# A change to a kernel

A Trainium2 kernel in raw Bass. Each change is traced through the code before it is run; then its result is given, and at the end why.

## The inputs

From the reference program:

~~~python
D_MODEL = 1024
BATCH = 1
SEQ = 512
DEPTH = 2
DEC_BATCH = 8
DEC_SEQ = 4
PAST_LEN = 256
PAGE_SIZE = 128
HEAD_DIM = 64
N_HEADS_A = 6
N_KV_A = 2
N_HEADS_B = 6
N_IDX_HEADS = 4
IDX_DIM = 64
TOPK_MAX = 256
POOL_WINDOWS = (2, 4, 8, 16)
N_POOL_GROUPS = 4
POOL_GROUP_DIM = 64
POOL_STATE = 15
WIDTH_A = N_HEADS_A * HEAD_DIM
WIDTH_KV_A = N_KV_A * HEAD_DIM
WIDTH_B = N_HEADS_B * HEAD_DIM
WIDTH_C = N_POOL_GROUPS * POOL_GROUP_DIM
MIX_WIDTH = WIDTH_A + WIDTH_B + WIDTH_C
IN_SPLITS = (WIDTH_A, WIDTH_KV_A, WIDTH_KV_A, N_IDX_HEADS * IDX_DIM, IDX_DIM, N_IDX_HEADS, WIDTH_B, WIDTH_B, WIDTH_B, WIDTH_C)
IN_WIDTH = sum(IN_SPLITS)
D_FF = 2816
CONV_WIDTH = 3
PLE_DIM = 256
ROPE_THETA = 10000.0
Q_BLOCK = 128
EPS = 1e-6
kernel_name = 'hybrid_dsa_stickbreak_pool_decoder_step'
~~~

The reference program's inputs, by name, type and shape:

~~~text
x_prompt: float32 [1, 512, 1024]
x_sample: float32 [8, 4, 1024]
cache_a_k: float32 [2, 20, 128, 2, 64]
cache_a_v: float32 [2, 20, 128, 2, 64]
cache_idx_k: float32 [2, 20, 128, 64]
cache_b_k: float32 [2, 20, 128, 6, 64]
cache_b_v: float32 [2, 20, 128, 6, 64]
state_pool: float32 [2, 8, 15, 256]
state_conv: float32 [2, 8, 2, 2816]
page_table: int32 [8, 2]
p_prompt: float32 [2, 1, 512, 256]
p_sample: float32 [2, 8, 4, 256]
g_attn: float32 [2, 1024]
w_in: float32 [2, 1024, 2372]
g_q_a: float32 [2, 64]
g_k_a: float32 [2, 64]
w_pool: float32 [2, 4, 64, 64]
pool_scale: float32 [2, 256]
w_out: float32 [2, 1024, 1024]
g_ffn: float32 [2, 1024]
w_up: float32 [2, 1024, 5632]
conv_w: float32 [2, 3, 2816]
conv_b: float32 [2, 2816]
w_down: float32 [2, 2816, 1024]
g_ple: float32 [2, 1024]
w_ple_gate: float32 [2, 1024, 1024]
w_ple_proj: float32 [2, 256, 1024]
~~~

## The kernel

This version passes the check below. Parts that the changes do not touch are left out, as marked.

~~~python
from contextlib import ExitStack
import concourse.bass as bass
import numpy as np
from concourse import mybir
F32 = mybir.dt.float32
F32R = mybir.dt.float32r
BF16 = mybir.dt.bfloat16
I32 = mybir.dt.int32
ALU = mybir.AluOpType
ACT = mybir.ActivationFunctionType
AX = mybir.AxisListType
P = 128
D = 1024
KD = D // P
LAYERS = 2
TP = 512
# ... lines 17 to 19 left out
T = TP + TS
# ... lines 21 to 25 left out
HD = 64
DFF = 2816
# ... lines 28 to 35 left out
U_IN, U_U, U_OUT, U_UP, U_DOWN, U_PROJ, U_GATE = 0, 20, 22, 30, 74, 98, 100
# ... lines 37 to 40 left out
MASKED = -3.0e38
TAKEN = -3.4e38
CUT = -3.2e38
PADDED = -3.1e38
# ... lines 45 to 50 stand in the diff
ACT_STEPS, DVE_STEPS = 30, 221
D_COS, D_SIN, D_MA, D_MB, D_BB = 0, 320, 640, 928, 1120
ND = 1152
V_ATTN, V_FFN, V_PLE, V_CW, V_CB, V_PS = 0, 8, 16, 24, 90, 112
NV = 114
F_QA, F_KA, F_QI, F_KI, F_QB, F_KB = 0, 3, 4, 6, 7, 10
CH_BLOCKS = [(F_QA, 4), (F_QI, 3), (F_QB, 3), (F_KB, 3)]
def shape_constants():
# ... lines 59 to 67 left out
    for m in range(2):
        for half in range(2):
# ... lines 70 to 92 left out
class Steps:
    def __init__(self, layer, per_layer):
        self.n, self.base = 0, layer * per_layer
    def step(self):
        self.n += 1
        return 1
    def value(self, n=None):
        return self.base + (self.n if n is None else n)
def build(nc, t_in, t_out):
    ctx = ExitStack()
    with ctx:
        def sb(name, shape, dt=F32, where=None):
            return (where or ctx).enter_context(nc.sbuf_tensor(name, shape, dt))
        hT = sb("hT", [P, KD, T])
        aH = sb("aH", [P, KD, T], F32R)
        aL = sb("aL", [P, KD, T], F32R)
# ... lines 109 to 119 left out
        att = ExitStack()
        featT = sb("featT", [P, 13, T], F32, att)
        V = sb("V", [P, TILES, 512], F32, att)
        dcon = sb("dcon", [P, ND], F32, att)
        wi = sb("wi", [P, TILES, 4], F32, att)
        part = ExitStack()
# ... lines 126 to 134 stand in the diff
        first16 = sb("first16", [P, 16], F32, part)
        u_c = sb("u_c", [P, 2, NB * 15], F32, part)
        pw = [sb(f"pw{i}", [P, 15 + TP + NB * 19], F32, part) for i in range(2)]
        pooled = sb("pooled", [P, 2, T], F32, part)
        w_pool = sb("w_pool", [P, 2, HD], F32, part)
        pst_tok = sb("pst_tok", [P, 2 * P], F32, part)
        u_tok = sb("u_tok", [P, 512], F32, part)
        stage = ExitStack()
# ... lines 143 to 147 left out
        hstat = sb("hstat", [P, TILES, 8], F32, stage)
        stage.close()
        stick = ExitStack()
        LW = 1280
# ... lines 152 to 157 stand in the diff
        KT = sb("KT", [P, 2, 640], F32, dec)
        VP = sb("VP", [P, NPAGES, 512], F32, dec)
        qim = sb("qim", [HD, NB, P], F32, dec)
        qam = sb("qam", [P, NB, 96], F32, dec)
# ... lines 162 to 175 left out
        dec.close()
# ... lines 177 to 201 left out
        ps = ctx.enter_context(nc.psum_tensor("ps", [P, 8, 512], F32))
# ... lines 203 to 223 left out
        ak_out, ix_out, bk_out, kv_out = sg("ak_out", 80), sg("ix_out", 80), sg("bk_out", 80), sg("kv_out", 160)
# ... lines 225 to 227 left out
        uo_tr, uo_ev, uo_out = sg("uo_tr", 1), sg("uo_ev", 1), sg("uo_out", 32)
        pooled_ok, y_mm, y_hi, y_lo = sg("pooled_ok", 2), sg("y_mm", 2), sg("y_hi", 2), sg("y_lo", 2)
        b_z, b_min, b_ln, b_max, b_diag = sg("b_z", 6), sg("b_min", 24), sg("b_ln", 24), sg("b_max", 24), sg("b_diag", 24)
        b_tri, b_exp, b_o, b_hi, b_lo = sg("b_tri", 6), sg("b_exp", 24), sg("b_o", 6), sg("b_hi", 6), sg("b_lo", 6)
        i_mm, i_relu, i_sc, i_diag, sel_ok = sg("i_mm", 12), sg("i_relu", 12), sg("i_sc", 12), sg("i_diag", 3), sg("sel_ok", 3)
        q_mm, q_max, q_exp, q_norm = sg("q_mm", 24), sg("q_max", 24), sg("q_exp", 24), sg("q_norm", 24)
        pt_mm, pt_ev, o_mm, o_hi, o_lo = sg("pt_mm", 24), sg("pt_ev", 24), sg("o_mm", 8), sg("o_hi", 8), sg("o_lo", 8)
# ... lines 235 to 249 left out
        dve_step, act_step = sg("dve_step", 0), sg("act_step", 0)
        held = sg("held", 0)
        ident = con[:, C_ID:C_ID + P]
        ntri, nones, mean = con[:, C_NTRI:C_NTRI + P], con[:, C_NONE:C_NONE + P], con[:, C_ONE:C_ONE + P]
        eps, one = con[:, C_EPS:C_EPS + 1], con[:, C_1:C_1 + 1]
        id_bf, bb_bf, ba_bf = con_bf[:, 0, :], con_bf[:, 1, :], con_bf[:, 2, :]
        def hold(eng):
            eng.sem_inc(held, 1)
        DOWN_BANK = [0, 4, 6, 4]
# ... lines 259 to 264 stand in the diff
        def halves(ap2):
            return ap2.rearrange("p (h n) -> p h n", h=2)
        def psh(b):
            return ps[:, b:b + 2, 0:HALF]
# ... lines 269 to 281 left out
        BN = [TP - P * i for i in range(4)]
        BOFF = [0, 512, 896, 1152]
        BPS = [(0, 0), (1, 0), (2, 0), (1, 384)]
        def bz(h, i, c0=0, n=None):
            b, o = BPS[i]
            n = BN[i] - c0 if n is None else n
            return ps[:, 3 * (h % 2) + b, o + c0:o + c0 + n]
        block = ctx.enter_context(nc.Block())
        @block.sync
        def _(sp):
# ... lines 292 to 296 left out
            with sp.Fori(0, LAYERS) as l:
                L = bass.ds(l, 1)
                def at(s, n):
                    return l * per_layer[s.name] + n
                def load_unit(u, i=0, per_turn=0):
# ... lines 302 to 318 left out
                    elif u < U_DOWN:
                        f2, val = (u - U_UP) // 2, (u - U_UP) % 2
                        cols = bass.ds(i * (P * per_turn // 2) + (f2 * P + val * DFF), P)
                        src = [(k8, t_in["w_up"][L, :, cols].rearrange("o (k p) n -> p (o k) n", p=P))]
                    elif u < U_PROJ:
                        m, part_ = divmod(u - U_DOWN, 3)
                        nk = DOWN_K[part_]
                        cols = bass.ds(i * (P * per_turn // 3) + m * P, P)
# ... lines 327 to 331 left out
                    else:
                        cols = slice(P * (u - U_GATE), P * (u - U_GATE) + P)
                        src = [(k8, t_in["w_ple_gate"][L, :, cols].rearrange("o (k p) n -> p (o k) n", p=P))]
# ... lines 335 to 347 left out
                sp.dma_start(gains[:, 0, :], t_in["g_q_a"][L, :].rearrange("o d -> (o d)").partition_broadcast(P)).then_inc(lay_ld, 16)
                sp.dma_start(gains[:, 1, :], t_in["g_k_a"][L, :].rearrange("o d -> (o d)").partition_broadcast(P)).then_inc(lay_ld, 16)
                for m in range(2):
                    sp.dma_start(w_pool[:, m, :], t_in["w_pool"][L, 2 * m:2 * m + 2].rearrange("o h c d -> (o h c) d")).then_inc(lay_ld, 16)
# ... lines 352 to 362 stand in the diff
                    for name, inner, to, landed in parts:
                        sp.dma_start(to, t_in[name][L, bass.ds(r, 1)].rearrange(f"o a p {inner} -> (o a p) {'(n d)' if inner == 'n d' else 'd'}")).then_inc(landed, 16)
                for pg in range(NPAGES + 3):
                    if pg < NPAGES:
                        if pg >= 3:
                            sp.wait_ge(kt_mm, at(kt_mm, pg - 2))
                            hold(sp)
# ... lines 370 to 375 stand in the diff
                sp.wait_ge(d_hi, at(d_hi, 2))
                hold(sp)
                sp.wait_ge(d_lo, at(d_lo, 2))
# ... lines 379 to 408 left out
        def _(pool):
            with pool.Fori(0, LAYERS) as l:
                L = bass.ds(l, 1)
                def at(s, n):
                    return l * per_layer[s.name] + n
# ... lines 414 to 433 left out
                def causal(t):
                    pool.wait_ge(i_sc, at(i_sc, 4 * t))
                    hold(pool)
                    blk = score[:, (t - 1) % 2, P * t:P * t + P]
                    pool.affine_select(out=blk, in_=blk, compare_op=ALU.is_ge, fill=MASKED, base=0,
                                       pattern=[[-1, P]], channel_multiplier=1).then_inc(i_diag, 1)
                for t in range(TILES):
                    pool.wait_ge(plain_ok, at(plain_ok, 5 + t + 1))
                    hold(pool)
                    store("b_k", t, "n d", r_tok[:, t, 0:384], bk_out)
                causal(1)
# ... lines 445 to 448 left out
                causal(2)
                pool.wait_ge(uo_ev, at(uo_ev, 1))
                hold(pool)
                pool.dma_start(t_out["pool_s"][L].rearrange("o b r c -> (o b r) c"), u_tok[0:NB * 15, 0:256]).then_inc(uo_out, 16)
                pool.dma_start(t_out["pool_p"][L, 0].rearrange("o r c -> (o r) c"), u_tok[0:15, 256:512]).then_inc(uo_out, 16)
                def diag(h):
                    for i in range(4):
                        pool.wait_ge(b_max, at(b_max, 4 * h + i + 1))
# ... lines 457 to 465 stand in the diff
                pool.wait_ge(y_hi, at(y_hi, 2))
                hold(pool)
                pool.wait_ge(y_lo, at(y_lo, 2))
                hold(pool)
                pool.wait_ge(uo_out, at(uo_out, 32))
# ... lines 471 to 502 left out
        def _(act):
            with act.Fori(0, LAYERS) as l:
                steps = Steps(l, ACT_STEPS)
                def at(s, n):
                    return l * per_layer[s.name] + n
                def copy(out, in_, scale=1.0):
                    return act.activation(out, in_, ACT.Copy, scale=scale)
                def split(u, i=0, per_turn=0):
# ... lines 511 to 513 left out
                    cols = unit_cols(u)
# ... lines 515 to 522 left out
                def inverse(out, mean_sq, scale=1.0):
                    act.activation(out, mean_sq, ACT.Ln, bias=eps, scale=scale).then_inc(act_step, steps.step())
                    act.wait_ge(act_step, steps.value())
# ... lines 526 to 529 left out
                def normed_hi(i, k0=0, k1=KD):
                    for k in range(k0, k1):
                        act.wait_ge(a_t, at(a_t, 8 * i + k + 1))
                        copy(aH[:, k, :], a_tmp[:, k % 2, :]).then_inc(a_hi, 1)
                act.wait_ge(vec_tr, at(vec_tr, 1))
                copy(vecT[:, :], ps[:, 0, 0:NV]).then_inc(vec_ev, 1)
# ... lines 536 to 541 left out
                def relu(t, e0, e1):
                    for e in range(e0, e1):
                        n = 4 * (t - 1) + e
                        act.wait_ge(i_mm, at(i_mm, n + 1))
                        if n >= 2:
                            act.wait_ge(i_sc, at(i_sc, n - 1))
                        act.activation(relu_s[:, n % 2, 0:P * (t + 1)], ps[:, 7, 0:P * (t + 1)], ACT.Relu,
                                       scale=0.125).then_inc(i_relu, 1)
                for c in range(5):
                    for j in range(4):
# ... lines 552 to 554 left out
                        if c >= 1:
                            for t in range(TILES):
# ... lines 557 to 563 left out
                                copy(out, in_, 0.125 if c == 3 else 1.0).then_inc(t_ev, 1)
# ... lines 565 to 569 left out
                    for t in range(TILES):
# ... lines 571 to 576 left out
                        if c == 0:
                            copy(x_tok[0:n, t, :], src).then_inc(p_ev, 1)
                        elif c == 1:
                            act.wait_ge(rope_ok, at(rope_ok, t + 1))
                            copy(V[0:n, t, 0:128], src[:, 0:128])
                            copy(x_tok[0:n, t, 0:324], src[:, 128:452]).then_inc(p_ev, 1)
                        elif c == 2:
                            act.wait_ge(t_mm, at(t_mm, 5 + t + 1))
                            act.wait_ge(ix_out, at(ix_out, 5 * 16))
                            copy(r_tok[0:n, t, 0:384], src[:, 0:384]).then_inc(plain_ok, 1)
                        elif c == 3:
                            act.wait_ge(t_mm, at(t_mm, 10 + t + 1))
                            copy(r_tok[0:n, t, 0:384], src[:, 0:384]).then_inc(plain_ok, 1)
                        else:
                            copy(V[0:n, t, 128:512], src[:, 0:384]).then_inc(p_ev, 1)
# ... lines 592 to 596 left out
                for m in range(2):
                    ins = copy(u_s[:, m, :, 0:15], ps[:, 7, 128 * m:128 * m + 120].rearrange("p (b r) -> p b r", r=15))
                ins.then_inc(ph_ev, 1)
                for m in range(2):
                    act.wait_ge(w_used, at(w_used, U_U + m + SPLIT + 1))
                    b = U_BANK[m]
                    copy(u_p[:, m, 15:15 + HALF], ps[:, b[0], 0:HALF])
                    copy(u_p[:, m, 15 + HALF:15 + TP], ps[:, b[1], 0:TP - HALF])
                    copy(u_s[:, m, :, 15:19], ps[:, b[1], TP - HALF:HALF].rearrange("p (b s) -> p b s", s=NS)).then_inc(u_ev, 1)
                    split(U_U + m + 2)
                def softplus(h):
                    first = steps.n
                    for i in range(4):
                        blk = Lb[:, h % 2, BOFF[i]:BOFF[i] + BN[i]]
                        act.wait_ge(b_min, at(b_min, 4 * h + i + 1))
                        act.activation(blk, blk, ACT.Exp).then_inc(act_step, steps.step())
                    for i in range(4):
# ... lines 614 to 622 stand in the diff
                        act.wait_ge(b_o, at(b_o, h))
                    for i in range(4):
                        act.activation(Ab[:, BOFF[i]:BOFF[i] + BN[i]], bz(h, i), ACT.Exp).then_inc(b_exp, 1)
                    if h + 2 < 6:
                        softplus(h + 2)
# ... lines 628 to 659 stand in the diff
                for pg in range(NPAGES):
                    act.wait_ge(kt_mm, at(kt_mm, pg + 1))
                    if pg == 0:
                        act.wait_ge(y_lo, at(y_lo, 2))
                    if pg >= 2:
                        act.wait_ge(kq_mm, at(kq_mm, pg - 1))
                    copy(KT[0:HD, pg % 2, 512:640], ps[0:HD, 7 - 3 * (pg % 2), 0:128])
                    copy(KT[:, pg % 2, 0:512], ps[:, 5 + pg % 2, :]).then_inc(kt_ev, 1)
                act.wait_ge(d_new, at(d_new, 1))
                act.activation(rel_d[:, :], ps[:, 0, 0:KEYS_S], ACT.Relu, scale=0.125).then_inc(d_relu, 1)
                act.wait_ge(d_min, at(d_min, 1))
                act.activation(L_d[:, :], L_d[:, :], ACT.Exp).then_inc(act_step, steps.step())
                act.activation(L_n[:, :], L_n[:, :], ACT.Exp).then_inc(act_step, steps.step())
                act.wait_ge(act_step, steps.value())
                act.activation(L_d[:, :], L_d[:, :], ACT.Ln, bias=one)
                act.activation(L_n[:, :], L_n[:, :], ACT.Ln, bias=con[0:TS, C_1:C_1 + 1]).then_inc(d_ln, 1)
                act.wait_ge(d_tri, at(d_tri, 1))
                act.activation(A_d[:, :], ps[:, 3, 0:384], ACT.Exp)
                act.activation(A_n[:, :], ps[0:TS, 4, 0:192], ACT.Exp).then_inc(d_A, 1)
                for n in range(2):
                    act.wait_ge(d_max, at(d_max, n + 1))
                    act.activation(P_d[:, n, :], ps[0:96, 1 + n, 0:KEYS_S], ACT.Exp, bias=st_d[:, n, 1:2], scale=0.125,
                                   accum_out=st_d[:, n, 2:3]).then_inc(d_exp, 1)
# ... lines 683 to 688 left out
                for n in range(2):
                    copy(aH[:, 3 * n:3 * n + 3, TP:T], ps[:, 3 * n, 0:96].rearrange("p (j q) -> p j q", q=TS)).then_inc(d_hi, 1)
# ... lines 691 to 695 left out
                copy(stT[:, :, :], ps[:, 5, 0:KF * 2 * NB].rearrange("p (f b) -> p f b", b=2 * NB)).then_inc(st_ev, 1)
                normed_hi(1)
                def ffn(slot, f, k, uo, i=0, per_turn=0):
# ... lines 699 to 705 left out
                    copy(g_s[:, :, 2:6], ps[:, b + 1, TP - HALF:HALF].rearrange("p (b s) -> p b s", s=NS)).then_inc(g_ev, 1)
                    act.wait_ge(g_ev, at(g_ev, f + 1))
                    act.activation(Cv[:, slot, :], G[:, slot, 0:GW - 2], ACT.Identity, bias=vec_at(V_CB, f),
                                   scale=vec_at(V_CW, f)).then_inc(c_1, 1)
# ... lines 710 to 714 left out
                    copy(act_at(actH, f), a_tmp[:, slot, :]).then_inc(f_hi, 1)
# ... lines 716 to 754 left out
        def _(dve):
# ... lines 756 to 771 left out
            with dve.Fori(0, LAYERS) as l:
                steps = Steps(l, DVE_STEPS)
                def at(s, n):
                    return l * per_layer[s.name] + n
# ... lines 776 to 781 left out
                def lo(out, full, hi):
                    return dve.tensor_tensor(out, full, hi.bitcast(F32), ALU.subtract)
# ... lines 784 to 835 left out
                def qk(t):
                    n = TOKW[t]
                    x = x_tok[0:n, t, :].rearrange("p (h d) -> p h d", d=HD)
                    dve.tensor_tensor(x, x, hstat[0:n, t, :].unsqueeze(2).to_broadcast([n, 8, HD]), ALU.mult).then_inc(dve_step, steps.step())
                    dve.wait_ge(dve_step, steps.value())
                    dve.tensor_tensor(x[:, 0:6, :], x[:, 0:6, :], gains[0:n, 0, :].unsqueeze(1).to_broadcast([n, 6, HD]), ALU.mult)
                    dve.tensor_tensor(x[:, 6:8, :], x[:, 6:8, :], gains[0:n, 1, :].unsqueeze(1).to_broadcast([n, 2, HD]), ALU.mult).then_inc(dve_step, steps.step())
                    dve.wait_ge(dve_step, steps.value())
                    rotate(t, 8, [(r_tok[0:n, t, 0:384], 0, 384, True), (r_tok[0:n, t, 384:512], 384, 512, False)])
                def index(t):
                    n = TOKW[t]
                    dve.wait_ge(t_mm, at(t_mm, t + 1))
                    if t == 0:
                        dve.wait_ge(ak_out, at(ak_out, 5 * 16))
                    dve.tensor_scalar(wi[0:n, t, :], x_tok[0:n, t, 320:324], 0.5, None, ALU.mult)
                    rotate(t, 5, [(r_tok[0:n, t, 0:320], 0, 320, False), (r_tok[0:n, t, 320:384], 256, 320, False)])
                def weigh(t, e0, e1):
                    W = P * (t + 1)
                    sc = score[:, (t - 1) % 2, 0:W]
                    for e in range(e0, e1):
                        n = 4 * (t - 1) + e
                        dve.wait_ge(i_relu, at(i_relu, n + 1))
                        if e == 0:
                            ins = dve.tensor_scalar(sc, relu_s[:, n % 2, 0:W], wi[:, t, 0:1], None, ALU.mult)
                        else:
                            dve.wait_ge(i_sc, at(i_sc, n))
                            ins = dve.scalar_tensor_tensor(sc, relu_s[:, n % 2, 0:W], wi[:, t, e:e + 1], sc, ALU.mult, ALU.add)
                        ins.then_inc(i_sc, 1)
                def select(t, r0, r1):
                    sc = score[:, (t - 1) % 2, 0:P * (t + 1)]
                    if r0 == r1:
                        return
                    if r0 == 0:
                        dve.wait_ge(i_diag, at(i_diag, t))
                    hold(dve)
                    for _ in range(r0, r1):
                        dve.max(m8[:, :], sc).then_inc(dve_step, steps.step())
                        dve.wait_ge(dve_step, steps.value())
                        hold(dve)
                        dve.match_replace(sc, m8[:, :], sc, TAKEN).then_inc(dve_step, steps.step())
                        dve.wait_ge(dve_step, steps.value())
                        hold(dve)
                    if r1 == ROUNDS:
                        dve.tensor_scalar(bias_p[:, t - 1, 0:P * (t + 1)], sc, CUT, NEG, ALU.is_gt, ALU.mult).then_inc(sel_ok, 1)
                for c in range(5):
                    for j in range(4):
# ... lines 882 to 888 left out
                        if c == 2:
                            for t in ((0,), (1,), (2,), (3, 4))[j]:
                                dve.wait_ge(p_ev, at(p_ev, 5 + t + 1))
                                index(t)
# ... lines 893 to 899 left out
                    if c >= 3:
                        weigh(c - 2, 3, 4)
                    if c == 0:
                        dve.wait_ge(hs_rec, at(hs_rec, 1))
                select(1, 12, 16)
# ... lines 905 to 911 stand in the diff
                    ins = dve.tensor_copy(u_c[:, m, :].rearrange("p (b r) -> p b r", r=15), u_s[:, m, :, NS:])
                ins.then_inc(u_cp, 1)
# ... lines 914 to 972 stand in the diff
                    dve.wait_ge(u_ev, at(u_ev, m + 1))
                    dve.wait_ge(ph_ev, at(ph_ev, 1))
                    dve.wait_ge(u_zero, at(u_zero, 1))
# ... lines 976 to 979 left out
                    for s in range(2 * m + 2):
# ... lines 981 to 983 left out
                        rows = slice(HD, P) if keep_low else slice(0, P)
                        dve.tensor_tensor(dst[0][rows, 2 * sh - 1:], src[0][rows, 2 * sh - 1:], src[0][rows, sh - 1:UN - sh], ALU.add)
                        dve.tensor_tensor(dst[1][rows, :, 2 * sh - 1:], src[1][rows, :, 2 * sh - 1:], src[1][rows, :, sh - 1:19 - sh], ALU.add).then_inc(dve_step, steps.step())
                        dve.wait_ge(dve_step, steps.value())
                        low, src = src, dst
                    for rows, s2 in ((slice(0, HD), low), (slice(HD, P), src)):
                        dve.scalar_tensor_tensor(pooled[rows, m, 0:TP], s2[0][rows, 15:], con[rows, C_INVW + m:C_INVW + m + 1],
                                                 up[rows, 15:], ALU.mult, ALU.subtract)
                        dve.tensor_tensor(first16[rows, :], s2[0][rows, 15:31],
                                          con[rows, C_INV16 + 16 * m:C_INV16 + 16 * m + 16], ALU.mult).then_inc(dve_step, steps.step())
                        dve.scalar_tensor_tensor(pooled[rows, m, TP:].rearrange("p (b s) -> p b s", s=NS), s2[1][rows, :, 15:],
                                                 con[rows, C_INVW + m:C_INVW + m + 1], us[rows, :, 15:], ALU.mult, ALU.subtract).then_inc(dve_step, steps.step())
# ... lines 996 to 1003 stand in the diff
                                             ALU.mult, ALU.subtract).then_inc(y_lo, 1)
                dve.wait_ge(d_zero, at(d_zero, 1))
                flat_qi = qim[:, :, :].rearrange("p b n -> p (b n)")
                for e in range(4):
                    rows = slice(HD * (e % 2), HD * (e % 2) + HD)
                    dst = bass.AP(qim, flat_qi.offset + TS * e, [list(flat_qi.ap[0]), [P + NS, NB], [1, NS]])
                    dve.tensor_copy(dst, featT[rows, F_QI + e // 2, TP:T].rearrange("p (b s) -> p b s", s=NS))
                    dve.tensor_copy(wic[TS * e:TS * e + TS, :], wi[0:TS, 4, e:e + 1])
                flat_qa = qam[:, :, :].rearrange("p b n -> p (b n)")
                for j in range(3):
                    dst = bass.AP(qam, flat_qa.offset + TS * j, [list(flat_qa.ap[0]), [96 + NS, NB], [1, NS]])
                    ins = dve.tensor_copy(dst, featT[:, F_QA + j, TP:T].rearrange("p (b s) -> p b s", s=NS))
                for i in range(2):
                    rows = slice(HD * i, HD * i + HD)
                    dve.tensor_copy(qbm[rows, :, i, :], featT[rows, F_QB:F_QB + 3, TP:T])
                dve.tensor_copy(bb_n[:, :], dcon[0:TS, D_BB:D_BB + TS])
                dve.memset(m8d[:, :], PADDED)
                dve.memset(sco_d[:, KEYS_S:], PADDED).then_inc(dve_step, steps.step())
                dve.wait_ge(dve_step, steps.value())
# ... lines 1023 to 1027 left out
                dve.tensor_scalar(rel_d[:, :], rel_d[:, :], wic[:, 0:1], None, ALU.mult).then_inc(d_rel, 1)
                dve.wait_ge(d_ln, at(d_ln, 1))
                dve.tensor_tensor(L_d[:, :], L_d[:, :], ps[:, 3, 0:384], ALU.max)
                dve.tensor_tensor(L_n[:, :], L_n[:, :], ps[0:TS, 4, 0:192], ALU.max).then_inc(dve_step, steps.step())
                dve.wait_ge(dve_step, steps.value())
                dve.tensor_tensor(L_n[:, :], L_n[:, :], dcon[0:TS, D_MB:D_MB + 192], ALU.mult).then_inc(d_sp, 1)
                dve.wait_ge(d_sum, at(d_sum, 1))
                dve.tensor_tensor(sco_d[:, 0:KEYS_S], ps[0:TS, 7, 0:KEYS_S], dcon[0:TS, D_MA:D_MA + KEYS_S], ALU.add).then_inc(dve_step, steps.step())
                dve.wait_ge(dve_step, steps.value())
                hold(dve)
                for _ in range(TOPK_S // 8):
                    dve.max(m8d[:, 0:8], sco_d[:, :]).then_inc(dve_step, steps.step())
                    dve.wait_ge(dve_step, steps.value())
                    hold(dve)
                    dve.match_replace(sco_d[:, :], m8d[:, 0:8], sco_d[:, :], TAKEN).then_inc(dve_step, steps.step())
                    dve.wait_ge(dve_step, steps.value())
                    hold(dve)
                dve.max(m8d[:, 0:8], sco_d[:, :]).then_inc(dve_step, steps.step())
                dve.wait_ge(dve_step, steps.value())
                hold(dve)
                dve.tensor_copy(m8d[:, 8:9], m8d[:, 0:1]).then_inc(dve_step, steps.step())
                dve.wait_ge(dve_step, steps.value())
                hold(dve)
                dve.match_replace(sco_d[:, :], m8d[:, 8:16], sco_d[:, :], TAKEN).then_inc(dve_step, steps.step())
                dve.wait_ge(dve_step, steps.value())
                hold(dve)
                dve.tensor_scalar(bias_d[:, :], sco_d[:, 0:KEYS_S], CUT, NEG, ALU.is_gt, ALU.mult).then_inc(d_bias, 1)
                dve.wait_ge(d_log, at(d_log, 1))
                for n in range(2):
                    dve.tensor_reduce(st_d[:, n, 0:1], ps[0:96, 1 + n, 0:KEYS_S], AX.X, ALU.max).then_inc(dve_step, steps.step())
                    dve.wait_ge(dve_step, steps.value())
                    dve.tensor_scalar(st_d[:, n, 1:2], st_d[:, n, 0:1], -0.125, None, ALU.mult).then_inc(d_max, 1)
                for n in range(2):
                    dve.wait_ge(d_exp, at(d_exp, n + 1))
                    dve.reciprocal(st_d[:, n, 3:4], st_d[:, n, 2:3]).then_inc(dve_step, steps.step())
                    dve.wait_ge(dve_step, steps.value())
                    dve.tensor_scalar(P_d[:, n, :], P_d[:, n, :], st_d[:, n, 3:4], None, ALU.mult).then_inc(d_nrm, 1)
                for n in range(2):
                    dve.wait_ge(d_hi, at(d_hi, n + 1))
                    lo(aL[:, 3 * n:3 * n + 3, TP:T], ps[:, 3 * n, 0:96].rearrange("p (j q) -> p j q", q=TS), aH[:, 3 * n:3 * n + 3, TP:T]).then_inc(d_lo, 1)
# ... lines 1068 to 1072 left out
                def ffn(slot, f, uo, i):
                    split(U_UP + uo + 2, i, 4)
                    dve.wait_ge(c_1, at(c_1, f + 1))
                    dve.scalar_tensor_tensor(Cv[:, slot, :], G[:, slot, 1:GW - 1], vec_at(V_CW + KF, f), Cv[:, slot, :],
                                             ALU.mult, ALU.add).then_inc(c_2, 1)
# ... lines 1078 to 1135 left out
        def _(pe):
# ... lines 1137 to 1147 left out
            with pe.Fori(0, LAYERS) as l:
                def at(s, n):
                    return l * per_layer[s.name] + n
# ... lines 1151 to 1201 left out
                def index(t, e):
                    if t == 3:
                        if e == 0:
                            pe.wait_ge(uo_ev, at(uo_ev, 1))
                        else:
                            pe.wait_ge(i_relu, at(i_relu, 8 + e))
                    elif e == 1:
                        pe.wait_ge(i_relu, at(i_relu, 4 * (t - 1) + 1))
                    else:
                        pe.wait_ge(t_ev, at(t_ev, 5 * (t + 1) + {0: 0, 2: 2, 3: 5}[e]))
                    rows = slice(HD * (e % 2), HD * (e % 2) + HD)
                    pe.matmul(ps[:, 7, 0:P * (t + 1)], featT[rows, F_QI + e // 2, P * t:P * t + P], featT[rows, F_KI, 0:P * (t + 1)],
                              start=True, stop=True).then_inc(i_mm, 1)
# ... lines 1215 to 1262 left out
                def logits(h):
                    rows = slice(HD * (h % 2), HD * (h % 2) + HD)
                    if h >= 2:
                        pe.wait_ge(b_exp, at(b_exp, 4 * (h - 1)))
                    for i in range(4):
                        mm = pe.matmul(bz(h, i), featT[rows, F_KB + h // 2, P * i:P * i + P], featT[rows, F_QB + h // 2, P * i:TP],
                                       start=i != 3, stop=True, skip_group_check=True)
                    mm.then_inc(b_z, 1)
                def remainders(h):
                    pe.wait_ge(b_diag, at(b_diag, 4 * h + 4))
                    for i in range(4):
                        pe.matmul(bz(h, i), ntri, Lb[:, h % 2, BOFF[i]:BOFF[i] + BN[i]], start=False, stop=False, skip_group_check=True)
                        for j in range(i + 1, 4):
                            pe.matmul(bz(h, i, P * (j - i)), nones, Lb[:, h % 2, BOFF[j]:BOFF[j] + BN[j]], start=False, stop=False, skip_group_check=True)
                        mm = pe.matmul(bz(h, i, 0, P), id_bf, bb_bf, start=False, stop=True, skip_group_check=True)
                    mm.then_inc(b_tri, 1)
                def b_out(h):
                    if h >= 1:
                        pe.wait_ge(b_lo, at(b_lo, h))
                    for i in range(4):
                        pe.wait_ge(b_exp, at(b_exp, 4 * h + i + 1))
# ... lines 1284 to 1294 stand in the diff
                        logits(h + 2)
                    if h + 1 < 6:
                        remainders(h + 1)
# ... lines 1298 to 1311 stand in the diff
                    if g >= 2:
                        pe.wait_ge(o_lo, at(o_lo, g - 1))
                    for b in range(t + 1):
# ... lines 1315 to 1331 stand in the diff
                for m in range(2):
                    pe.wait_ge(pooled_ok, at(pooled_ok, m + 1))
                    hold(pe)
                    for g in range(2):
                        rows = slice(HD * g, HD * g + HD)
                        for half in range(2):
                            mm = pe.matmul(ps[rows, 2 * m + half, 0:HALF], w_pool[rows, m, :], pooled[rows, m, HALF * half:HALF * half + HALF],
                                           start=True, stop=True)
                    mm.then_inc(y_mm, 1)
                pe.wait_ge(o_lo, at(o_lo, 8))
                pe.wait_ge(y_lo, at(y_lo, 2))
                def page_turn(pg):
                    pe.wait_ge(kp_ld[pg % 3], at(kp_ld[pg % 3], 48 * (pg // 3 + 1)))
                    hold(pe)
                    if pg >= 2:
                        pe.wait_ge(kt_ev, at(kt_ev, pg - 1))
                        hold(pe)
                    pe.transpose(ps[0:HD, 7 - 3 * (pg % 2), 0:P], KP[:, pg % 3, 512:576], ident)
# ... lines 1350 to 1352 left out
                def page_logits(pg):
                    b, p = pg // 2, pg % 2
                    kt = KT[:, pg % 2, :]
                    pe.wait_ge(kt_ev, at(kt_ev, pg + 1))
                    cols = slice(P * p, P * p + P)
                    pe.matmul(ps[:, 0, cols], qim[:, b, :], kt[0:HD, 512:640], start=pg == 0, stop=True, skip_group_check=True)
                    for n in range(2):
                        rows = slice(HD * n, HD * n + HD)
# ... lines 1361 to 1374 left out
                for e in range(4):
                    rows = slice(HD * (e % 2), HD * (e % 2) + HD)
                    pe.matmul(ps[TS * e:TS * e + TS, 0, PAST:KEYS_S], featT[rows, F_QI + e // 2, TP:T], featT[rows, F_KI, TP:T],
                              start=False, stop=True, skip_group_check=True)
                for n in range(2):
                    rows = slice(HD * n, HD * n + HD)
# ... lines 1381 to 1401 left out
                pe.matmul(zn.rearrange("p (h q) -> p h q", q=TS), id_bf[0:TS, 0:TS], bb_n[:, :].unsqueeze(1).to_broadcast([TS, 6, TS]), **g).then_inc(d_tri, 1)
# ... lines 1403 to 1417 left out
                for h in range(6):
                    half, j = h % 2, h // 2
                    pe.matmul(ps[HD * half:HD * half + HD, 3, TS * j:TS * j + TS], V[0:TS, 4, P + HD * h:P + HD * h + HD],
                              A_n[:, TS * h:TS * h + TS], start=j == 0, stop=True, skip_group_check=True)
                for pg in range(NPAGES):
# ... lines 1423 to 1429 left out
                    for h in range(6):
                        half, j = h % 2, h // 2
# ... lines 1432 to 1529 left out
    for kind, lead, rows in (("p", (LAYERS, 1), TP), ("s", (LAYERS, NB), NS)):
# ... lines 1531 to 1549 left out
~~~

## The check

Each version is built for the chip and then run in the instruction-level simulator with its race detector on. The run must end, and the outputs must be finite and agree with the reference within bounds. A version can fail by a data race, a semaphore race, a deadlock, NaN or inf, wrong values, a read of memory that it has not written, or a refusal by the build. The simulator fills memory that was never written with NaN and refuses most reads of bytes that still belong to an earlier tile.

## Change 1, to the kernel above

~~~diff
--- before.py
+++ after.py
@@ -45,6 +45,7 @@
 NEG = -1.0e30
 KEYS_S = PAST + TS
 ROUNDS = TOPK_P // 8
+SOFT = 4
 GROUP_K = (2, 3, 5, 6, 7)
 C_ID, C_NTRI, C_NONE, C_ONE, C_M01, C_BB, C_BA, C_INVW, C_INV16, C_EPS, C_1 = 0, 128, 256, 384, 512, 640, 768, 896, 898, 930, 931
 NC = 932
@@ -126,9 +127,8 @@
         score = sb("score", [P, 2, TP], F32, part)
         relu_s = sb("relu_s", [P, 2, TP], F32, part)
         bias_p = sb("bias_p", [P, 3, TP], BF16, part)
-        prob = sb("prob", [P, 2, TP], F32, part)
         probT = sb("probT", [P, 4, 3, P], F32, part)
-        stat = sb("stat", [P, 2, 4], F32, part)
+        stat = sb("stat", [P, SOFT, 4], F32, part)
         m8 = sb("m8", [P, 8], F32, part)
         u_p = sb("u_p", [P, 2, 15 + TP], F32, part)
         u_s = sb("u_s", [P, 2, NB, 15 + NS], F32, part)
@@ -152,6 +152,9 @@
         Lb = sb("Lb", [P, 2, LW], F32, stick)
         Ab = sb("Ab", [P, LW], F32, stick)
         stick.close()
+        soft = ExitStack()
+        prob = sb("prob", [P, SOFT, TP], F32, soft)
+        soft.close()
         part.close()
         dec = ExitStack()
         KP = sb("KP", [P, 3, 576], F32, dec)
@@ -259,6 +262,7 @@
         SUM_BANK = [6, 6, 2]
         PP_BANK, PROJ_BANK = [0, 1, 4], [0, 4, 6]
         KEEP_BANK = [6, 7, 6, 7, 6, 7]
+        SOFT_BANK = [0, 1, 6, 7]
         U_BANK = [(4, 5), (6, 0)]
         def act_at(of, f):
             return of[:, bass.ds(f, 1), :].rearrange("p o n -> p (o n)")
@@ -352,11 +356,7 @@
                 sp.dma_start(pst_tok[0:NB * 15, :], t_in["state_pool"][L].rearrange("o b r c -> (o b r) c")).then_inc(lay_ld, 16)
                 for u in range(RAW, U_OUT + RAW):
                     load_unit(u)
-                sp.wait_ge(y_hi, at(y_hi, 2))
-                hold(sp)
-                sp.wait_ge(y_lo, at(y_lo, 2))
-                hold(sp)
-                sp.wait_ge(uo_out, at(uo_out, 32))
+                sp.wait_ge(sel_ok, at(sel_ok, 3))
                 hold(sp)
                 def load_page(pg, parts):
                     r = sp.value_load(pages[0:1, pg:pg + 1], min_val=0, max_val=NPOOL - 1)
@@ -370,6 +370,13 @@
                         k, landed = KP[:, pg % 3, :], kp_ld[pg % 3]
                         load_page(pg, [("cache_a_k", "n d", k[:, 0:128], landed), ("cache_b_k", "n d", k[:, 128:512], landed),
                                        ("cache_idx_k", "d", k[:, 512:576], landed)])
+                    if pg == 3:
+                        sp.wait_ge(y_hi, at(y_hi, 2))
+                        hold(sp)
+                        sp.wait_ge(y_lo, at(y_lo, 2))
+                        hold(sp)
+                        sp.wait_ge(uo_out, at(uo_out, 32))
+                        hold(sp)
                     if pg >= 3:
                         v, landed = VP[:, pg - 3, :], vp_ld[(pg - 3) // 4]
                         load_page(pg - 3, [("cache_a_v", "n d", v[:, 0:128], landed), ("cache_b_v", "n d", v[:, 128:512], landed)])
@@ -457,9 +464,9 @@
                         hold(pool)
                         blk = Lb[:, h % 2, BOFF[i]:BOFF[i] + P]
                         pool.tensor_tensor(blk, blk, con[:, C_M01:C_M01 + P], ALU.mult).then_inc(b_diag, 1)
-                causal(3)
                 diag(0)
                 diag(1)
+                causal(3)
                 for h in range(6):
                     if h + 2 < 6:
                         diag(h + 2)
@@ -614,9 +621,10 @@
                         blk = Lb[:, h % 2, BOFF[i]:BOFF[i] + BN[i]]
                         act.wait_ge(act_step, steps.value(first + i + 1))
                         act.activation(blk, blk, ACT.Ln, bias=one).then_inc(b_ln, 1)
-                relu(3, 0, 4)
-                softplus(0)
-                softplus(1)
+                for h in range(2):
+                    relu(3, h, h + 1)
+                    softplus(h)
+                relu(3, 2, 4)
                 for h in range(6):
                     act.wait_ge(b_tri, at(b_tri, h + 1))
                     if h >= 1:
@@ -628,32 +636,29 @@
                     half = slice(HD * (h % 2), HD * (h % 2) + HD)
                     act.wait_ge(b_o, at(b_o, h + 1))
                     copy(aH[half, 3 + h // 2, 0:TP], ps[half, 6, :]).then_inc(b_hi, 1)
-                for m in range(25):
+                for m in range(24 + 2):
                     if m < 24:
                         t = m // 6
                         W = P * (t + 1)
                         act.wait_ge(q_max, at(q_max, m + 1))
-                        if m >= 2:
-                            act.wait_ge(pt_mm, at(pt_mm, m - 1))
-                        act.activation(prob[:, m % 2, 0:W], ps[:, m % 2, 0:W], ACT.Exp, bias=stat[:, m % 2, 1:2],
-                                       scale=0.125, accum_out=stat[:, m % 2, 2:3]).then_inc(q_exp, 1)
-                    if m >= 1:
-                        c = m - 1
+                        if m >= SOFT:
+                            act.wait_ge(pt_mm, at(pt_mm, m - SOFT + 1))
+                        act.activation(prob[:, m % SOFT, 0:W], ps[:, SOFT_BANK[m % SOFT], 0:W], ACT.Exp, bias=stat[:, m % SOFT, 1:2],
+                                       scale=0.125, accum_out=stat[:, m % SOFT, 2:3]).then_inc(q_exp, 1)
+                    c = m - 2
+                    if c >= 0:
                         t, g, j = c // 6, c // 3, c % 3
                         act.wait_ge(pt_mm, at(pt_mm, c + 1))
                         if j == 0 and g >= 1:
                             act.wait_ge(o_mm, at(o_mm, g))
                         copy(probT[:, 0:t + 1, j, :], ps[:, 2 + c % 2, 0:P * (t + 1)].rearrange("p (b q) -> p b q", q=P)).then_inc(pt_ev, 1)
-                    if m >= 4 and m % 3 == 1:
-                        o_copy_g = m // 3 - 1
-                        n = o_copy_g % 2
+                    if c >= 3 and c % 3 == 0 or c == 23:
+                        g = c // 3 if c == 23 else c // 3 - 1
+                        n = g % 2
                         half = slice(HD * n, HD * n + HD)
-                        act.wait_ge(o_mm, at(o_mm, o_copy_g + 1))
-                        copy(aH[half, 0:3, P * (o_copy_g // 2):P * (o_copy_g // 2) + P],
+                        act.wait_ge(o_mm, at(o_mm, g + 1))
+                        copy(aH[half, 0:3, P * (g // 2):P * (g // 2) + P],
                              ps[half, 4 + n, 0:384].rearrange("p (j q) -> p j q", q=P)).then_inc(o_hi, 1)
-                g, n, half = 7, 1, slice(HD, P)
-                act.wait_ge(o_mm, at(o_mm, 8))
-                copy(aH[half, 0:3, P * 3:P * 4], ps[half, 5, 0:384].rearrange("p (j q) -> p j q", q=P)).then_inc(o_hi, 1)
                 for m in range(2):
                     act.wait_ge(y_mm, at(y_mm, m + 1))
                     act.activation(halves(aH[:, 6 + m, :]), psh(2 * m), ACT.Copy, scale=vec(V_PS + m)).then_inc(y_hi, 1)
@@ -905,7 +910,6 @@
                 split(U_OUT)
                 select(2, 0, 4)
                 split(U_OUT + 1)
-                select(2, 4, 8)
                 dve.wait_ge(u_ev, at(u_ev, 2))
                 dve.wait_ge(ph_ev, at(ph_ev, 1))
                 for m in range(2):
@@ -914,59 +918,7 @@
                 dve.wait_ge(uo_tr, at(uo_tr, 1))
                 dve.tensor_copy(u_tok[0:NB * 15, 0:256], ps[0:NB * 15, 7, 0:256])
                 dve.tensor_copy(u_tok[0:15, 256:512], ps[0:15, 7, 256:512]).then_inc(uo_ev, 1)
-                def clamp(h):
-                    dve.wait_ge(b_z, at(b_z, h + 1))
-                    for i in range(4):
-                        dve.tensor_scalar(Lb[:, h % 2, BOFF[i]:BOFF[i] + BN[i]], bz(h, i), 40.0, None, ALU.min).then_inc(b_min, 1)
-                def soft_max0(h):
-                    for i in range(4):
-                        blk = Lb[:, h % 2, BOFF[i]:BOFF[i] + BN[i]]
-                        dve.wait_ge(b_ln, at(b_ln, 4 * h + i + 1))
-                        dve.tensor_tensor(blk, blk, bz(h, i), ALU.max).then_inc(b_max, 1)
-                dve.wait_ge(bk_out, at(bk_out, 5 * 16))
-                weigh(3, 0, 4)
-                for h in range(2):
-                    clamp(h)
-                    soft_max0(h)
-                for h in range(6):
-                    t, r = (2, 8) if h == 0 else (3, 4 * h - 4)
-                    step = 0 if h == 5 else 4 if h == 0 else 2
-                    if h + 2 < 6:
-                        clamp(h + 2)
-                    select(t, r, r + step)
-                    if h + 2 < 6:
-                        soft_max0(h + 2)
-                    half = slice(HD * (h % 2), HD * (h % 2) + HD)
-                    dve.wait_ge(b_hi, at(b_hi, h + 1))
-                    lo(aL[half, 3 + h // 2, 0:TP], ps[half, 6, :], aH[half, 3 + h // 2, 0:TP]).then_inc(b_lo, 1)
-                    select(t, r + step, r + 2 * step)
-                def row_max(m):
-                    t = m // 6
-                    dve.wait_ge(q_mm, at(q_mm, m + 1))
-                    if m >= 2:
-                        dve.wait_ge(q_exp, at(q_exp, m - 1))
-                    dve.tensor_reduce(stat[:, m % 2, 0:1], ps[:, m % 2, 0:P * (t + 1)], AX.X, ALU.max).then_inc(dve_step, steps.step())
-                    dve.wait_ge(dve_step, steps.value())
-                    dve.tensor_scalar(stat[:, m % 2, 1:2], stat[:, m % 2, 0:1], -0.125, None, ALU.mult).then_inc(q_max, 1)
-                row_max(0)
-                for m in range(24):
-                    if m + 1 < 24:
-                        row_max(m + 1)
-                    dve.wait_ge(q_exp, at(q_exp, m + 1))
-                    if m >= 2:
-                        dve.wait_ge(q_norm, at(q_norm, m - 1))
-                    dve.reciprocal(stat[:, m % 2, 3:4], stat[:, m % 2, 2:3]).then_inc(dve_step, steps.step())
-                    dve.wait_ge(dve_step, steps.value())
-                    pr = prob[:, m % 2, 0:P * (m // 6 + 1)]
-                    dve.tensor_scalar(pr, pr, stat[:, m % 2, 3:4], None, ALU.mult).then_inc(q_norm, 1)
-                    if m >= 4 and m % 3 == 1:
-                        g = m // 3 - 1
-                        n = g % 2
-                        half = slice(HD * n, HD * n + HD)
-                        cols = slice(P * (g // 2), P * (g // 2) + P)
-                        dve.wait_ge(o_hi, at(o_hi, g + 1))
-                        lo(aL[half, 0:3, cols], ps[half, 4 + n, 0:384].rearrange("p (j q) -> p j q", q=P), aH[half, 0:3, cols]).then_inc(o_lo, 1)
-                for m in range(2):
+                def pool_means(m):
                     UN = 15 + TP
                     if m:
                         dve.wait_ge(pooled_ok, at(pooled_ok, m))
@@ -996,8 +948,68 @@
                         dve.wait_ge(dve_step, steps.value())
                         ins = dve.tensor_tensor(pooled[rows, m, 0:16], first16[rows, :], up[rows, 15:31], ALU.subtract)
                     ins.then_inc(pooled_ok, 1)
-                dve.wait_ge(o_hi, at(o_hi, 8))
-                lo(aL[HD:P, 0:3, P * 3:P * 4], ps[HD:P, 5, 0:384].rearrange("p (j q) -> p j q", q=P), aH[HD:P, 0:3, P * 3:P * 4]).then_inc(o_lo, 1)
+                def clamp(h):
+                    dve.wait_ge(b_z, at(b_z, h + 1))
+                    for i in range(4):
+                        dve.tensor_scalar(Lb[:, h % 2, BOFF[i]:BOFF[i] + BN[i]], bz(h, i), 40.0, None, ALU.min).then_inc(b_min, 1)
+                def soft_max0(h):
+                    for i in range(4):
+                        blk = Lb[:, h % 2, BOFF[i]:BOFF[i] + BN[i]]
+                        dve.wait_ge(b_ln, at(b_ln, 4 * h + i + 1))
+                        dve.tensor_tensor(blk, blk, bz(h, i), ALU.max).then_inc(b_max, 1)
+                dve.wait_ge(bk_out, at(bk_out, 5 * 16))
+                for h in range(2):
+                    weigh(3, h, h + 1)
+                    clamp(h)
+                    select(2, 4 + 2 * h, 6 + 2 * h)
+                    soft_max0(h)
+                weigh(3, 2, 4)
+                for h in range(6):
+                    t, r = (2, 8) if h == 0 else (3, 4 * h - 4)
+                    step = 0 if h == 5 else 4 if h == 0 else 2
+                    if h + 2 < 6:
+                        clamp(h + 2)
+                    select(t, r, r + step)
+                    if h + 2 < 6:
+                        soft_max0(h + 2)
+                    half = slice(HD * (h % 2), HD * (h % 2) + HD)
+                    dve.wait_ge(b_hi, at(b_hi, h + 1))
+                    lo(aL[half, 3 + h // 2, 0:TP], ps[half, 6, :], aH[half, 3 + h // 2, 0:TP]).then_inc(b_lo, 1)
+                    select(t, r + step, r + 2 * step)
+                    if h >= 4:
+                        pool_means(h - 4)
+                def row_max(m):
+                    t, a = m // 6, m % SOFT
+                    dve.wait_ge(q_mm, at(q_mm, m + 1))
+                    if m >= SOFT:
+                        dve.wait_ge(q_exp, at(q_exp, m - SOFT + 1))
+                    dve.tensor_reduce(stat[:, a, 0:1], ps[:, SOFT_BANK[a], 0:P * (t + 1)], AX.X, ALU.max).then_inc(dve_step, steps.step())
+                    dve.wait_ge(dve_step, steps.value())
+                    dve.tensor_scalar(stat[:, a, 1:2], stat[:, a, 0:1], -0.125, None, ALU.mult).then_inc(q_max, 1)
+                row_max(0)
+                row_max(1)
+                for m in range(24):
+                    a = m % SOFT
+                    if m + 2 < 24:
+                        row_max(m + 2)
+                    dve.wait_ge(q_exp, at(q_exp, m + 1))
+                    if m >= SOFT:
+                        dve.wait_ge(q_norm, at(q_norm, m - SOFT + 1))
+                    dve.reciprocal(stat[:, a, 3:4], stat[:, a, 2:3]).then_inc(dve_step, steps.step())
+                    dve.wait_ge(dve_step, steps.value())
+                    pr = prob[:, a, 0:P * (m // 6 + 1)]
+                    dve.tensor_scalar(pr, pr, stat[:, a, 3:4], None, ALU.mult).then_inc(q_norm, 1)
+                    if m >= 6 and m % 3 == 0:
+                        g = m // 3 - 2
+                        n = g % 2
+                        half = slice(HD * n, HD * n + HD)
+                        cols = slice(P * (g // 2), P * (g // 2) + P)
+                        dve.wait_ge(o_hi, at(o_hi, g + 1))
+                        lo(aL[half, 0:3, cols], ps[half, 4 + n, 0:384].rearrange("p (j q) -> p j q", q=P), aH[half, 0:3, cols]).then_inc(o_lo, 1)
+                for g in range(6, 8):
+                    half, n = slice(HD * (g % 2), HD * (g % 2) + HD), g % 2
+                    dve.wait_ge(o_hi, at(o_hi, g + 1))
+                    lo(aL[half, 0:3, P * 3:P * 4], ps[half, 4 + n, 0:384].rearrange("p (j q) -> p j q", q=P), aH[half, 0:3, P * 3:P * 4]).then_inc(o_lo, 1)
                 for m in range(2):
                     dve.wait_ge(y_hi, at(y_hi, m + 1))
                     dve.scalar_tensor_tensor(halves(aL[:, 6 + m, :]), psh(2 * m), vec(V_PS + m), halves(aH[:, 6 + m, :]).bitcast(F32),
@@ -1284,11 +1296,13 @@
                         mm = pe.matmul(ps[HD * (h % 2):HD * (h % 2) + HD, 6, P * i:TP], V[:, i, P + HD * h:P + HD * h + HD],
                                        Ab[:, BOFF[i]:BOFF[i] + BN[i]], start=i == 0, stop=i == 3, skip_group_check=True)
                     mm.then_inc(b_o, 1)
-                for e in range(4):
-                    index(3, e)
+                index(3, 0)
                 logits(0)
+                index(3, 1)
                 logits(1)
+                index(3, 2)
                 remainders(0)
+                index(3, 3)
                 for h in range(6):
                     b_out(h)
                     if h + 2 < 6:
@@ -1298,14 +1312,17 @@
                 def a_logits(m):
                     t, n, j = m // 6, m % 6 // 3, m % 3
                     rows, W = slice(HD * n, HD * n + HD), P * (t + 1)
-                    if m >= 2:
-                        pe.wait_ge(q_exp, at(q_exp, m - 1))
-                    else:
+                    if m >= SOFT:
+                        pe.wait_ge(q_exp, at(q_exp, m - SOFT + 1))
+                    elif m == 0:
                         pe.wait_ge(b_exp, at(b_exp, 24))
+                    elif m == 2:
+                        pe.wait_ge(b_lo, at(b_lo, 6))
+                    b = SOFT_BANK[m % SOFT]
                     if m % 6 == 0 and t >= 1:
                         pe.wait_ge(sel_ok, at(sel_ok, t))
-                    pe.matmul(ps[:, m % 2, 0:W], featT[rows, F_QA + j, P * t:P * t + P], featT[rows, F_KA, 0:W], start=True, stop=False)
-                    pe.matmul(ps[:, m % 2, 0:W], id_bf, ba_bf if t == 0 else bias_p[:, t - 1, 0:W], start=False, stop=True).then_inc(q_mm, 1)
+                    pe.matmul(ps[:, b, 0:W], featT[rows, F_QA + j, P * t:P * t + P], featT[rows, F_KA, 0:W], start=True, stop=False)
+                    pe.matmul(ps[:, b, 0:W], id_bf, ba_bf if t == 0 else bias_p[:, t - 1, 0:W], start=False, stop=True).then_inc(q_mm, 1)
                 def a_out(g):
                     t, n = g // 2, g % 2
                     pe.wait_ge(pt_ev, at(pt_ev, 3 * g + 3))
@@ -1315,17 +1332,17 @@
                         mm = pe.matmul(ps[HD * n:HD * n + HD, 4 + n, 0:384], V[:, b, HD * n:HD * n + HD], probT[:, b, :, :],
                                        start=b == 0, stop=b == t)
                     mm.then_inc(o_mm, 1)
-                a_logits(0)
-                a_logits(1)
+                for m in range(SOFT):
+                    a_logits(m)
                 for m in range(24):
                     pe.wait_ge(q_norm, at(q_norm, m + 1))
                     if m >= 2:
                         pe.wait_ge(pt_ev, at(pt_ev, m - 1))
                     for b in range(m // 6 + 1):
-                        mm = pe.transpose(ps[:, 2 + m % 2, P * b:P * b + P], prob[:, m % 2, P * b:P * b + P], ident)
+                        mm = pe.transpose(ps[:, 2 + m % 2, P * b:P * b + P], prob[:, m % SOFT, P * b:P * b + P], ident)
                     mm.then_inc(pt_mm, 1)
-                    if m + 2 < 24:
-                        a_logits(m + 2)
+                    if m + SOFT < 24:
+                        a_logits(m + SOFT)
                     if m >= 3 and m % 3 == 0:
                         a_out(m // 3 - 1)
                 a_out(7)
~~~

### Trace

1. The diff by hunk:
- `SOFT = 4` is added. `prob` leaves `part` and grows to 4 slots; `stat` has 4 slots.
- `prob` is now in `soft`, opened after `stick.close()`.
- `SOFT_BANK = [0, 1, 6, 7]`.
- SP: page loads start after `sel_ok` 3; the waits on `y_hi`, `y_lo` and `uo_out` move to `pg == 3`.
- Pool: `causal(3)` moves after `diag(1)`.
- ACT: `relu(3)` is interleaved with `softplus`; softmax runs 26 trips, copying `c = m - 2`.
- DVE: `pool_means` becomes a function called at h = 4 and 5; `weigh(3)` and `select(2)` are interleaved; `row_max` looks 2 ahead; the `lo` tail covers groups 6 and 7.
- PE: `index(3, e)` is interleaved with `logits` and `remainders(0)`; `a_logits` runs 4 ahead.

2. Layout, in bytes per partition from the base of `part`: `score` 0–4096, `relu_s` to 8192, `bias_p` to 11264, `probT` to 17408, `stat` 64 and `m8` 32 to 17504, `u_p` to 21720, `u_s` to 22944, `first16` to 23008, `u_c` to 23968, `pw` to 29404, `pooled` to 33760, `w_pool` to 34272, `pst_tok` to 35296, `u_tok` to 37344. `Lb` is 37344–47584 and `Ab` ends at 52704. `prob` is 8192 bytes, 37344–45536, inside `Lb`. `part` shrank by 4064 bytes, so space does not grow.

3. Does `prob` overwrite a live `Lb`? The first exp of the softmax is on ACT after h = 5, which waited `b_tri` 6. That increment is on the last matmul of `remainders(5)`, the last reader of `Lb`, itself behind `b_diag` 24, hence Pool and DVE. Stage data under it was already covered by the `bk_out` wait before `clamp(0)`. The alias is ordered.

4. Do early page loads hit live data? `KP` is 3*576*4 = 6912 bytes, covering `score` and 2816 bytes of `relu_s`. `bias_p` starts at 8192. `KT` (6912–12032) is written by ACT after `y_lo` 2; `VP` starts at 12032 and loads only for pg >= 3. `sel_ok` 3 comes from `select(3, 14, 16)` at h = 4 (`ROUNDS` is 16, as `select(1, 12, 16)` shows), whose `tensor_scalar` is the last `score` read. The last `relu_s` read is weigh n = 11, before it on DVE; ACT's last write is behind `i_relu` 12; Pool's `causal(3)` is behind `i_diag` 3. All of them precede the load.

5. `VP` covers `pooled`, `u_tok` and part of `prob`. At pg = 3 SP waits for `y_hi` 2, `y_lo` 2 and `uo_out` 32 before `load_page(0, ...)` into `VP`. The `KP` load for pg 3 waits `kt_mm` 1, which PE issues after its own `y_lo` wait. Nothing circular: `y_lo` needs no page. Pool's wait list for the later `dec` tensors is untouched.

6. Interleaving, by hand. PE `index(3,0)` waits `uo_ev` 1; `logits(0)` writes banks 0, 1, 2. Bank 0 held the U projection: was it read? `uo_ev` follows DVE's wait for `u_ev` 2, which is ACT's last copy from banks 6 and 0, and ACT's `t_ev` copies into `featT` and V copies precede it in ACT's in-order queue. So the loss of the `i_relu` 11 wait ahead of `logits(0)` is harmless.
- ACT relu n = 8 needs `i_mm` 9, gives `i_relu` 9. DVE weigh e = 0, `clamp(0)` on `b_z` 1, `select(2,4,6)`, `soft_max0(0)` on `b_ln` 4 from `softplus(0)`.
- PE `index(3,1)` on `i_relu` 9, then `logits(1)`; ACT relu n = 9 needs `i_sc` 8, met. DVE weigh e = 1, `clamp(1)`, `soft_max0(1)`.
- PE `index(3,2)` on `i_relu` 10; `remainders(0)` needs `b_diag` 4 from Pool's `diag(0)`, which no longer stands behind `causal(3)`. With the old Pool order this would cycle: `i_sc` 12 needs `i_mm` 12, issued after `remainders(0)`. The new order closes that.
- `index(3,3)` waits `i_relu` 11; relu n = 11 waits `i_sc` 10. DVE reaches `i_sc` 12; Pool, past `diag(1)` on `b_max` 8, runs `causal(3)`. `select(3,0,2)` at h = 1 waits `i_diag` 3. No cycle.

7. Rounds of t = 2: 0–4, 4–6, 6–8, 8–12, 12–16. For t = 3: h = 1..4 give 0–16; h = 5 has step 0 and returns. DVE steps moved without changing the count, so 221 holds.

8. `pool_means(0)` and `(1)` keep their `u_ev`, `ph_ev`, `u_zero` and `pooled_ok` waits; its `pw` and `pooled` are not under `Lb`, `prob` or `KP`. Lines 976 to 979 are left out, but they move with the body.

9. Banks of the softmax. m = 0 waits `b_exp` 24, freeing 0–5. m = 2 on bank 6 waits `b_lo` 6, behind `b_hi` 6: both readers done. Bank 7 at m = 3: the last relu is behind `i_relu` 12, which DVE passed long before `b_lo` 6. m = 4 reuses bank 0 after `q_exp` 1; row max 0 came before that exp. Transposes use 2 and 3 and `a_out` 4 and 5, free after `b_exp` 24.

10. Slots. exp m waits `pt_mm` m-3, i.e. transpose m-4 finished; `row_max(m)` waits `q_exp` m-3 before rewriting `stat[:, a, 1:2]`; the reciprocal waits `q_norm` m-3 before column 3. `reciprocal(m-4)` read column 2 before its norm and transpose, so exp m may overwrite it. Each RAW inside DVE has its `dve_step` wait.

11. Could the deeper pipeline deadlock? First trips: DVE takes `row_max` 0, 1, 2, needing `q_mm` 3, which PE issues before any transpose. ACT m = 2 copies c = 0 on `pt_mm` 1, from `q_norm` 1, from `q_exp` 1. ACT m = 4 needs `q_max` 5 (DVE trip 2, `q_mm` 5 from PE trip 0) and copies c = 2, giving `pt_ev` 3. PE trip 3 runs `a_logits(7)` on `q_exp` 4, then `a_out(0)` on `pt_ev` 3. ACT m = 5 waits `o_mm` 1 at c = 3, then emits `o_hi` 1; DVE trip 6 emits `o_lo` 1.
Middle: `a_out(g)` at PE trip 3g+3 wants `o_lo` g-1, from DVE trip 3g, whose `o_hi` g-1 is at ACT trip 3g-1 on `o_mm` g-1 from PE trip 3g-3. Always earlier.
End: c = 21 gives g = 6, c = 23 gives g = 7. `a_out(7)` needs `pt_ev` 24, copied just before ACT waits `o_mm` 8, and `o_lo` 6, from DVE trip 21. The DVE tail takes `o_hi` 7 and 8 with banks 4 and 5, columns 384–512.

12. The following y matmuls write banks 0–3. exp 20 and 21 are behind `q_norm` 24, and copies 22 and 23 behind `pt_ev` 24 in `a_out(7)`. Page transposes on 7, 4, 5, 6 come after `o_lo` 8 and `y_lo` 2. Nothing collides.

13. Operands: every form existed before; only indices changed. `aH` and `aL` targets are the same halves and columns.

14. Weighing: no fault was found. The riskiest new accesses are `KP` loads over `score` and `relu_s`, closed by `sp.wait_ge(sel_ok, at(sel_ok, 3))`, and `prob` over `Lb`, closed by ACT's `b_tri` 6 wait. Remaining doubt lies in left-out lines. The forecast is a pass.

Verdict before the run: it passes the check (chance of passing: 88 in 100).

### Result

The version passed the check.

## Why change 1 passed

A near version deadlocked:

~~~text
DeadlockException: Deadlock detected!
simulate(): machine quiescent with 40 timeline(s) still parked — deadlock:
  core 0 I-1933: parked on SemWait { wait: SyncWait { sync_type: semaphore, id: 164, ant_name: Some("i_sc"), wait_mode: sem_ge_reg, wait_value: None, wait_reg: Some("Pool_tmp_1930") }, receive_overhead_ns: 8 }
  core 0 I-2703: parked on SemWait { wait: SyncWait { sync_type: semaphore, id: 162, ant_name: Some("i_mm"), wait_mode: sem_ge_reg, wait_value: None, wait_reg: Some("Activation_tmp_2700") }, receive_overhead_ns: 4 }
[cut]
~~~

From that version to this one:

~~~diff
--- before.py
+++ after.py
@@ -465,7 +465,7 @@
                         blk = Lb[:, h % 2, BOFF[i]:BOFF[i] + P]
                         pool.tensor_tensor(blk, blk, con[:, C_M01:C_M01 + P], ALU.mult).then_inc(b_diag, 1)
-                causal(3)
                 diag(0)
                 diag(1)
+                causal(3)
                 for h in range(6):
                     if h + 2 < 6:
~~~

The place most easily broken is Pool's order against the new PE order. PE now issues `remainders(0)` before `index(3, 3)`, and `remainders(0)` begins with `pe.wait_ge(b_diag, at(b_diag, 4 * h + 4))`, that is `b_diag` 4. Only Pool's `diag(0)` supplies it. `causal(3)` waits for `i_sc` 12, which needs `i_relu` 12, which needs `i_mm` 12 from `index(3, 3)`.

With `causal(3)` first, the ring closes: Pool on `i_sc` 12, DVE on `i_relu` 12, ACT on `i_mm` 12, PE on `b_diag` 4. The message shows Pool's I-1933 parked on `i_sc` and Activation's I-2703 on `i_mm`. Its wait values are None and the rest is cut, so 12 and the DVE and PE links are likely, read from the code.

Here `diag(0)` and `diag(1)` precede `causal(3)`. They wait only for `b_max` up to 8, which needs `i_mm` up to 9 for head 0 and 10 for head 1, both issued before `remainders(0)`. In the kernel before the change `causal(3)` stood first safely, because all four `index(3, e)` came before `logits(0)`.

The rule comes from the code: each engine meets its waits in program order, so no increment may stand behind a wait that depends on it. The same ring of waits would stall a chip; not run.

The trace in hindsight. The forecast was right. Step 6 decided it: "With the old Pool order this would cycle: i_sc 12 needs i_mm 12, issued after `remainders(0)`", exactly the near version's stop. The result settles, for the simulator, the doubts on `prob` over `Lb`, on `KP` over `score`, and on the deeper softmax pipeline of step 11. Places that rested on left-out lines include the stage data behind `bk_out` in step 3 and the omitted lines in the body of `pool_means` in step 8. Step 14 named the early page loads as the riskiest access, though the near version broke on Pool's order.

To carry over. When a change interleaves two instruction chains on one engine, follow every wait of the first chain to the engine that feeds it, and check that this engine is not held earlier by a wait on the second chain's last step.
